# Order of the group-norm halves against the residual and layer-norm steps on the Vector engine in the token-mixer loop

A Trainium2 kernel in raw Bass, reviewed for correctness before it was run.

## The reference

~~~python
import jax, jax.numpy as jnp
from jax import lax
import numpy as np
D_MODEL = 1024
BATCH = 1
SEQ = 2048
DEPTH = 1
D_MIX = D_MODEL
HEAD_DIM = 64
D_A = D_MIX // 4
D_B = D_MIX // 4
D_C = D_MIX // 4
D_D = D_MIX - D_A - D_B - D_C
H_B = D_B // HEAD_DIM
H_C = D_C // HEAD_DIM
CONF_KERNEL = 31
LRU_CONV = 4
LRU_C = 8.0
SHORT_CONV = 3
LORA_W = 32
LORA_A = 32
LORA_G = 64
C_COLS = 3 * D_C + LORA_W + LORA_A + LORA_G
P_IN = 2 * D_A + 2 * D_B + C_COLS + 3 * D_D
RWKV_GN_EPS = 64e-5
N_EXPERTS = 64
TOP_K = 8
N_GROUPS = 8
TOPK_GROUPS = 4
E_PER_GROUP = N_EXPERTS // N_GROUPS
D_EXPERT = 256
D_SHARED = 256
ROUTED_SCALE = 2.5
MOE_BLOCK = 128
ALPHA = (2.0 * DEPTH) ** 0.25
BETA = (8.0 * DEPTH) ** -0.25
LN_EPS = 1e-5
kernel_name = "hybrid_conv_lru_rwkv7_shortconv_moe_deepnorm"
def _layer_norm(x, g, b, eps=LN_EPS):
    xf = x.astype(jnp.float32)
    mu = jnp.mean(xf, -1, keepdims=True)
    var = jnp.mean(jnp.square(xf - mu), -1, keepdims=True)
    return ((xf - mu) * lax.rsqrt(var + eps)).astype(x.dtype) * g + b
def _causal_dwconv(x, w):
    k = w.shape[0]
    return lax.conv_general_dilated(
        x, w[:, None, :].astype(x.dtype), window_strides=(1,), padding=[(k - 1, 0)],
        dimension_numbers=("NWC", "WIO", "NWC"), feature_group_count=x.shape[-1])
def _conformer_conv(pa, conv_a, conv_a_bias, ln_a_g, ln_a_b):
    val, gate = jnp.split(pa, 2, axis=-1)
    hid = val * jax.nn.sigmoid(gate)
    hid = _causal_dwconv(hid, conv_a) + conv_a_bias
    return jax.nn.silu(_layer_norm(hid, ln_a_g, ln_a_b))
def _linear_scan(a, bx):
    def combine(left, right):
        a_l, b_l = left
        a_r, b_r = right
        return a_l * a_r, a_r * b_l + b_r
    _, h = lax.associative_scan(combine, (a, bx), axis=1)
    return h
def _rg_lru(pb, conv_b, conv_b_bias, w_rg, b_rg, w_ig, b_ig, lru_lambda):
    bsz, s, _ = pb.shape
    xb, gb = jnp.split(pb, 2, axis=-1)
    u = _causal_dwconv(xb, conv_b) + conv_b_bias
    uh = u.reshape(bsz, s, H_B, HEAD_DIM)
    r = jax.nn.sigmoid((jnp.einsum("bshd,hde->bshe", uh, w_rg).reshape(bsz, s, D_B) + b_rg).astype(jnp.float32))
    i = jax.nn.sigmoid((jnp.einsum("bshd,hde->bshe", uh, w_ig).reshape(bsz, s, D_B) + b_ig).astype(jnp.float32))
    log_a = -LRU_C * r * jax.nn.softplus(-lru_lambda.astype(jnp.float32))
    a = jnp.exp(log_a)
    mult = jnp.sqrt(-jnp.expm1(2.0 * log_a))
    h = _linear_scan(a, mult * (i * u.astype(jnp.float32)))
    return h.astype(pb.dtype) * jax.nn.gelu(gb, approximate=True)
def _rwkv7_scan(r, decay, k, v, kk, a):
    bsz, _, h, n = r.shape
    def step(state, inp):
        r_t, w_t, k_t, v_t, kk_t, a_t = inp
        s_kk = jnp.einsum("bhij,bhj->bhi", state, kk_t)
        state = (state * w_t[:, :, None, :]
                 - s_kk[..., None] * (kk_t * a_t)[:, :, None, :]
                 + v_t[..., None] * k_t[:, :, None, :])
        return state, jnp.einsum("bhij,bhj->bhi", state, r_t)
    seq_major = tuple(jnp.moveaxis(t, 1, 0) for t in (r, decay, k, v, kk, a))
    state0 = jnp.zeros((bsz, h, n, n), jnp.float32)
    _, y = lax.scan(step, state0, seq_major)
    return jnp.moveaxis(y, 0, 1)
def _rwkv7_mix(pc, mu_c, w0, w_w2, a0, w_a2, w_g2, k_k, k_a, r_k, gn_g, gn_b):
    bsz, s, _ = pc.shape
    f32 = jnp.float32
    prev = jnp.pad(pc, ((0, 0), (1, 0), (0, 0)))[:, :-1]
    xs = pc + (prev - pc) * mu_c
    r, k, v, xw, xa, xg = jnp.split(
        xs, [D_C, 2 * D_C, 3 * D_C, 3 * D_C + LORA_W, 3 * D_C + LORA_W + LORA_A], axis=-1)
    wlog = -jax.nn.softplus(-(w0 + jnp.tanh(xw) @ w_w2).astype(f32)) - 0.5
    decay = jnp.exp(-jnp.exp(wlog))
    a = jax.nn.sigmoid((a0 + xa @ w_a2).astype(f32))
    g = (jax.nn.sigmoid(xg) @ w_g2).astype(f32)
    kf = k.astype(f32)
    kk = (kf * k_k).reshape(bsz, s, H_C, HEAD_DIM)
    kk = kk * lax.rsqrt(jnp.sum(kk * kk, -1, keepdims=True) + 1e-12)
    kf = kf * (1.0 + (a - 1.0) * k_a)
    rh = r.astype(f32).reshape(bsz, s, H_C, HEAD_DIM)
    kh = kf.reshape(bsz, s, H_C, HEAD_DIM)
    vh = v.astype(f32).reshape(bsz, s, H_C, HEAD_DIM)
    y = _rwkv7_scan(rh, decay.reshape(bsz, s, H_C, HEAD_DIM), kh, vh, kk,
                    a.reshape(bsz, s, H_C, HEAD_DIM))
    mu = jnp.mean(y, -1, keepdims=True)
    var = jnp.mean(jnp.square(y - mu), -1, keepdims=True)
    y = ((y - mu) * lax.rsqrt(var + RWKV_GN_EPS)).reshape(bsz, s, D_C) * gn_g + gn_b
    bonus = jnp.sum(rh * kh * r_k, -1, keepdims=True) * vh
    y = (y + bonus.reshape(bsz, s, D_C)) * g
    return y.astype(pc.dtype)
def _short_conv(pd, conv_d):
    gb, gc, hd = jnp.split(pd, 3, axis=-1)
    return gb * _causal_dwconv(gc * hd, conv_d)
def _token_mixers(u, w_in, w_out, conv_a, conv_a_bias, ln_a_g, ln_a_b, conv_b, conv_b_bias,
                  w_rg, b_rg, w_ig, b_ig, lru_lambda, mu_c, w0, w_w2, a0, w_a2, w_g2,
                  k_k, k_a, r_k, gn_g, gn_b, conv_d):
    proj = u @ w_in
    pa, pb, pc, pd = jnp.split(
        proj, [2 * D_A, 2 * D_A + 2 * D_B, 2 * D_A + 2 * D_B + C_COLS], axis=-1)
    y_a = _conformer_conv(pa, conv_a, conv_a_bias, ln_a_g, ln_a_b)
    y_b = _rg_lru(pb, conv_b, conv_b_bias, w_rg, b_rg, w_ig, b_ig, lru_lambda)
    y_c = _rwkv7_mix(pc, mu_c, w0, w_w2, a0, w_a2, w_g2, k_k, k_a, r_k, gn_g, gn_b)
    y_d = _short_conv(pd, conv_d)
    y = jnp.concatenate([y_a, y_b, y_c, y_d], axis=-1)
    return y @ w_out
def _moe_ffn(u, w_router, e_bias, w13, w2, ws13, ws2):
    bsz, s, d = u.shape
    n = bsz * s
    h = u.reshape(n, d)
    scores = jax.nn.sigmoid((h @ w_router).astype(jnp.float32))
    biased = scores + e_bias.astype(jnp.float32)
    grp = biased.reshape(n, N_GROUPS, E_PER_GROUP)
    grp_score = jnp.sum(lax.top_k(grp, 2)[0], axis=-1)
    _, top_grp = lax.top_k(grp_score, TOPK_GROUPS)
    keep = jnp.sum(jax.nn.one_hot(top_grp, N_GROUPS, dtype=jnp.int32), axis=-2) > 0
    masked = jnp.where(jnp.repeat(keep, E_PER_GROUP, axis=-1), biased, -jnp.inf)
    _, idx = lax.top_k(masked, TOP_K)
    wts = jnp.take_along_axis(scores, idx, axis=-1)
    wts = wts / jnp.sum(wts, -1, keepdims=True) * ROUTED_SCALE
    nk = n * TOP_K
    flat_e = idx.reshape(nk)
    flat_w = wts.reshape(nk)
    flat_tok = jnp.arange(nk, dtype=jnp.int32) // TOP_K
    order = jnp.argsort(flat_e)
    se = flat_e[order]
    counts = jnp.bincount(flat_e, length=N_EXPERTS)
    padded = (counts + MOE_BLOCK - 1) // MOE_BLOCK * MOE_BLOCK
    pad_end = jnp.cumsum(padded)
    pad_start = pad_end - padded
    start = jnp.cumsum(counts) - counts
    dest = pad_start[se] + jnp.arange(nk, dtype=jnp.int32) - start[se]
    n_blocks = (nk + N_EXPERTS * (MOE_BLOCK - 1) + MOE_BLOCK - 1) // MOE_BLOCK
    cap = n_blocks * MOE_BLOCK
    buf_tok = jnp.full((cap,), n, jnp.int32).at[dest].set(flat_tok[order])
    buf_w = jnp.zeros((cap,), jnp.float32).at[dest].set(flat_w[order])
    block_start = jnp.arange(n_blocks, dtype=jnp.int32) * MOE_BLOCK
    block_e = jnp.minimum(jnp.searchsorted(pad_end, block_start, side="right"), N_EXPERTS - 1)
    h_pad = jnp.concatenate([h, jnp.zeros((1, d), h.dtype)], axis=0)
    def body(acc, blk):
        tok, wt, e = blk
        xb = jnp.take(h_pad, tok, axis=0)
        gate, up = jnp.split(xb @ w13[e], 2, axis=-1)
        y = (jax.nn.silu(gate) * up) @ w2[e]
        return acc.at[tok].add(y.astype(jnp.float32) * wt[:, None]), None
    acc0 = jnp.zeros((n + 1, d), jnp.float32)
    acc, _ = lax.scan(body, acc0, (buf_tok.reshape(n_blocks, MOE_BLOCK),
                                   buf_w.reshape(n_blocks, MOE_BLOCK), block_e))
    sg, su = jnp.split(h @ ws13, 2, axis=-1)
    shared = (jax.nn.silu(sg) * su) @ ws2
    return (acc[:n].astype(u.dtype) + shared).reshape(bsz, s, d)
def setup_inputs(seed: int = 0) -> dict:
    key = jax.random.key(seed)
    ks = iter(jax.random.split(key, 64))
    L = DEPTH
    def nrm(shape, scale):
        return jax.random.normal(next(ks), shape, jnp.float32) * scale
    def near_one(shape):
        return 1.0 + nrm(shape, 0.02)
    out = {}
    out["x"] = nrm((BATCH, SEQ, D_MODEL), 1.0)
    out["c"] = nrm((BATCH, D_MODEL), 1.0)
    out["w_mod"] = nrm((L, D_MODEL, 6 * D_MODEL), 0.1 * D_MODEL ** -0.5)
    out["b_mod"] = nrm((L, 6 * D_MODEL), 0.01)
    out["w_in"] = nrm((L, D_MODEL, P_IN), D_MODEL ** -0.5)
    out["w_out"] = nrm((L, D_MIX, D_MODEL), BETA * D_MIX ** -0.5)
    out["conv_a"] = nrm((L, CONF_KERNEL, D_A), CONF_KERNEL ** -0.5)
    out["conv_a_bias"] = nrm((L, D_A), 0.01)
    out["ln_a_g"] = near_one((L, D_A))
    out["ln_a_b"] = nrm((L, D_A), 0.01)
    out["conv_b"] = nrm((L, LRU_CONV, D_B), LRU_CONV ** -0.5)
    out["conv_b_bias"] = nrm((L, D_B), 0.01)
    out["w_rg"] = nrm((L, H_B, HEAD_DIM, HEAD_DIM), HEAD_DIM ** -0.5)
    out["b_rg"] = nrm((L, D_B), 0.01)
    out["w_ig"] = nrm((L, H_B, HEAD_DIM, HEAD_DIM), HEAD_DIM ** -0.5)
    out["b_ig"] = nrm((L, D_B), 0.01)
    ua = jax.random.uniform(next(ks), (L, D_B), jnp.float32, 0.9, 0.999)
    sa = ua ** (1.0 / LRU_C)
    out["lru_lambda"] = jnp.log(sa) - jnp.log1p(-sa)
    out["mu_c"] = jax.random.uniform(next(ks), (L, C_COLS), jnp.float32)
    out["w0"] = jax.random.uniform(next(ks), (L, D_C), jnp.float32, -6.5, -1.5)
    out["w_w2"] = nrm((L, LORA_W, D_C), 0.1 * LORA_W ** -0.5)
    out["a0"] = nrm((L, D_C), 0.1)
    out["w_a2"] = nrm((L, LORA_A, D_C), 0.1 * LORA_A ** -0.5)
    out["w_g2"] = nrm((L, LORA_G, D_C), LORA_G ** -0.5)
    out["k_k"] = 0.85 + nrm((L, D_C), 0.02)
    out["k_a"] = near_one((L, D_C))
    out["r_k"] = nrm((L, H_C, HEAD_DIM), 0.1)
    out["gn_g"] = near_one((L, D_C))
    out["gn_b"] = nrm((L, D_C), 0.01)
    out["conv_d"] = nrm((L, SHORT_CONV, D_D), SHORT_CONV ** -0.5)
    out["ln1_g"] = near_one((L, D_MODEL))
    out["ln1_b"] = nrm((L, D_MODEL), 0.01)
    out["w_router"] = nrm((L, D_MODEL, N_EXPERTS), D_MODEL ** -0.5)
    out["e_bias"] = nrm((L, N_EXPERTS), 0.01)
    out["w13"] = nrm((L, N_EXPERTS, D_MODEL, 2 * D_EXPERT), D_MODEL ** -0.5)
    out["w2"] = nrm((L, N_EXPERTS, D_EXPERT, D_MODEL), BETA * D_EXPERT ** -0.5)
    out["ws13"] = nrm((L, D_MODEL, 2 * D_SHARED), D_MODEL ** -0.5)
    out["ws2"] = nrm((L, D_SHARED, D_MODEL), BETA * D_SHARED ** -0.5)
    out["ln2_g"] = near_one((L, D_MODEL))
    out["ln2_b"] = nrm((L, D_MODEL), 0.01)
    return out
def reference(x, c, w_mod, b_mod, w_in, w_out, conv_a, conv_a_bias, ln_a_g, ln_a_b,
              conv_b, conv_b_bias, w_rg, b_rg, w_ig, b_ig, lru_lambda, mu_c, w0, w_w2,
              a0, w_a2, w_g2, k_k, k_a, r_k, gn_g, gn_b, conv_d, ln1_g, ln1_b,
              w_router, e_bias, w13, w2, ws13, ws2, ln2_g, ln2_b):
    c_act = jax.nn.silu(c)
    for l in range(DEPTH):
        mod = (c_act @ w_mod[l] + b_mod[l])[:, None, :]
        sh1, sc1, g1, sh2, sc2, g2 = jnp.split(mod, 6, axis=-1)
        u = x * (1.0 + sc1) + sh1
        mix = _token_mixers(u, w_in[l], w_out[l], conv_a[l], conv_a_bias[l], ln_a_g[l], ln_a_b[l],
                            conv_b[l], conv_b_bias[l], w_rg[l], b_rg[l], w_ig[l], b_ig[l],
                            lru_lambda[l], mu_c[l], w0[l], w_w2[l], a0[l], w_a2[l], w_g2[l],
                            k_k[l], k_a[l], r_k[l], gn_g[l], gn_b[l], conv_d[l])
        x = _layer_norm(ALPHA * x + (1.0 + g1) * mix, ln1_g[l], ln1_b[l])
        u = x * (1.0 + sc2) + sh2
        ffn = _moe_ffn(u, w_router[l], e_bias[l], w13[l], w2[l], ws13[l], ws2[l])
        x = _layer_norm(ALPHA * x + (1.0 + g2) * ffn, ln2_g[l], ln2_b[l])
    return x
_drawn_inputs = setup_inputs
def setup_inputs(seed=0):
    import zlib
    import numpy as np
    out = dict(_drawn_inputs(seed))
    spreads = {}
    factors = {'conv_a_bias': 3.557,
     'ln_a_g': 3.593,
     'ln_a_b': 4.664,
     'b_rg': 36.141,
     'b_ig': 30.557,
     'w_w2': 8.0,
     'k_k': 4.184,
     'k_a': 4.599,
     'gn_g': 4.183,
     'gn_b': 5.845,
     'ln2_g': 7.426,
     'ln2_b': 15.687}
    for name, (base, spread) in spreads.items():
        noise = np.random.default_rng([zlib.crc32(name.encode()), seed]).standard_normal(out[name].shape)
        drawn = base * np.exp(spread * noise) if base else spread * noise
        out[name] = __import__('jax').numpy.asarray(drawn.astype(out[name].dtype))
    for name, factor in factors.items():
        out[name] = (out[name] * factor).astype(out[name].dtype)
    return out
~~~

## The kernel before

This version failed with a data race:

~~~text
RaceCondition: Single-core race (core 0)
WRITE(tmp0) without proper synchronization with prior op READ(tmp0) that updates x1_even_stored to 16, but this WRITE only waited on x1_even_stored >= 0. The prior op is SDMA packets on HWDGE queue of SP (qSPDynamicHW) engines 0,1,2,3,4,5,6,7,8,9,10,11,12,13,14,15 (#31 on engine 0).
Prior Instruction I-569 :  SP DMACopy wait:S[dve_steps]>=254 out=[dt.float32@x1_rows_set:R[SP_tmp_548][[1024, 128], [1, 1024]], R64[SP_bcreg1_lo:SP_bcreg1_hi]] in=[dt.float32@tmp0_set:[[1024, 128], [1, 1024]], R64[SP_bcreg1_lo:SP_bcreg1_hi]] queue=qSPDynamicHW mode=Copy oob_is_err=True cce_op=AluOpType.bypass single_packet=False ant_dge_precooked=True  update:S[x1_even_stored]+=16
Current Instruction I-2537 : DVE TensorTensor wait:S[dve_steps]>=257 out=[dt.float32@tmp0_set+256:[[1024, 128], [512, 2], [1, 256]]] in=[dt.float32@tmp0_set+256:[[1024, 128], [512, 2], [1, 256]], dt.float32@tmp2_set+256:[[1024, 128], [512, 2], [1, 256]]] op=AluOpType.mult  update:S[dve_steps]++1
~~~

Parts that the change does not touch are left out, as marked.

~~~python
from contextlib import ExitStack
import concourse.bass as bass
from concourse import mybir
P = 128
D = 1024
DC = D // P
SEQ = 2048
TB = 512
NTB = SEQ // TB
NCH = TB // P
NPROJ = 2688
NPT = NPROJ // P
GRP = 3
NGRP = NPT // GRP
HALO_A, HALO_B, HALO_D = 30, 3, 2
NE = 64
TOPK = 8
NGR = 8
DE = 256
NBLK = 192
CAP = SEQ
LEVELS = [1, 2, 4, 8, 16, 32, 64]
ALPHA = 2.0 ** 0.25
LN_EPS = 1e-5
GN_EPS = 64e-5
ROUTED_SCALE = 2.5
EM05 = 0.6065306597126334
NEG = -1.0e30
# ... lines 29 to 32 left out
ACT = mybir.ActivationFunctionType
ALU = mybir.AluOpType
AX_X = mybir.AxisListType.X
CV = {}
# ... lines 37 to 40 left out
NCV = sum(w for _, w in CV.values())
# ... lines 42 to 54 left out
def build(nc, t):
    top = ExitStack()
    def dram(name, shape, dt=F32):
        return nc.dram_tensor(name, shape, dt, kind="Internal").ap()
    U2 = dram("u2_rows", (SEQ + P, D))
    X1 = dram("x1_rows", (SEQ, D))
    YACC = dram("y_acc", (SEQ + P, D))
    LISTS = dram("expert_lists", ((NE + 1) * CAP, 2), I32)
# ... lines 63 to 65 left out
    handles = [top.enter_context(nc.semaphore(n)) for n in names]
    span = range(min(h.num for h in handles), max(h.num for h in handles) + 1)
    assert len(span) == len(handles)
    lists_written = top.enter_context(nc.semaphore("lists_written"))
    wout_loaded = top.enter_context(nc.semaphore("wout_loaded"))
# ... lines 71 to 80 left out
    def sb(stack, name, shape, dt=F32):
        return stack.enter_context(nc.sbuf_tensor(name, shape, dt))
    bank = [top.enter_context(nc.psum_tensor(f"bank{i}", [P, 512], F32)) for i in range(8)]
# ... lines 84 to 134 left out
    ARENA = 45 * 256
# ... lines 136 to 156 left out
    MC = 6 * D // 512
# ... lines 158 to 330 left out
    TAIL = list(range(7, NPT))
    EVEN = lambda n: WE if n % 2 == 0 else WO
# ... lines 333 to 336 left out
    with nc.Fori(0, NTB) as it:
      with nc.Block() as block:
# ... lines 339 to 373 left out
        def _(pe):
# ... lines 375 to 529 left out
            OTHERS, RWKV = (0, 1, 2, 3, 6, 7), (4, 5)
# ... lines 531 to 720 left out
                if tt:
                    need(act, SS, tt - 1)
                for n in range(2):
                    do(act.activation(ysh[:, n * 512:(n + 1) * 512], bank[2 + n][:, :], ACT.Copy), ("ysh", tt), wait=False)
        @block.vector
        def _(dve):
            do = stepper(dve, DV)
            v = lambda a: flat(a).rearrange("p (a b) -> p a b", b=P)
            krv = lambda j: kr[:, :, :, j, :].rearrange("p a b c -> p (a b) c")
            for c in range(DC):
                do(dve.tensor_scalar(ut[:, c, :], ut[:, c, :], sccol[:, c:c + 1], shcol[:, c:c + 1], ALU.mult, ALU.add), ("ut", c), wait=False)
            for j in (6, 0, 2, 4):
                m = 1 if j == 6 else 2
                need(dve, AC, ("evac", j + m - 1))
                if j == 6:
                    d = tmp[6][:, 0:1, :]
                else:
                    d = tmp[{0: 0, 2: 1, 4: 2}[j]][:, :, :]
                do(dve.tensor_copy(pclast[:, j:j + m], pc[:, j:j + m, TB]), wait=False)
                do(dve.tensor_tensor(d, pc[:, j:j + m, 0:TB], pc[:, j:j + m, 1:1 + TB], ALU.subtract))
                for i in range(m):
                    x = pc[:, j + i, 1:1 + TB]
                    do(dve.scalar_tensor_tensor(out=x, in0=d[:, i, :], scalar=cvc("mu_c", j + i), in1=x, op0=ALU.mult, op1=ALU.add),
                       ("xs", j + i))
            def gate_a(n):
                need(dve, PE, ("proj", n))
                need(dve, AC, ("evac", n - 1))
                do(dve.tensor_tensor(hid[:, (n - 8) // 2, HALO_A:], bank[n % 4][:, :], ya[:, (n - 8) // 2, :], ALU.mult), ("evac", n), wait=False)
            gate_a(8)
            for ct in range(2):
                do(dve.tensor_scalar(tmp[4][:, ct, :], pc[:, 2 + ct, 1:1 + TB], cvc("k_k", ct), None, ALU.mult))
                do(dve.tensor_tensor(tmp[6][:, ct, :], tmp[4][:, ct, :], tmp[4][:, ct, :], ALU.mult), "kksq")
            gate_a(10)
            for ct in range(2):
                need(dve, AC, ("sig_w", ct))
                do(dve.tensor_tensor_scan(tmp[2][:, ct, :], scan_keep[:, :], tmp[0][:, ct, :], 0.0, ALU.mult, ALU.add))
            mid = v(tmp[2])[:, :, P // 2 - 1:P // 2].to_broadcast([P, 2 * NCH, P])
            do(dve.tensor_tensor(v(tmp[3]), v(tmp[2]), mid, ALU.subtract))
            do(dve.tensor_tensor(flat(tmp[0]), flat(tmp[3]), flat(tmp[0]), ALU.subtract), "csx")
            taps = [(ct, k) for k in range(30, -1, -1) for ct in range(2)]
            tapped = []
            def tap(count):
                for _ in range(count):
                    if not taps:
                        return
                    ct, k = taps.pop(0)
                    if k < 30:
                        dve.wait_ge(DV.sem, tapped.pop(0))
                    a, x = ya[:, ct, :], hid[:, ct, k:k + TB]
                    if k == 30:
                        do(dve.tensor_scalar(a, x, cvc("conv_a", 2 * k + ct), cvc("conv_a_bias", ct), ALU.mult, ALU.add), wait=False)
                    else:
                        do(dve.scalar_tensor_tensor(out=a, in0=x, scalar=cvc("conv_a", 2 * k + ct), in1=a, op0=ALU.mult, op1=ALU.add),
                           "conv_a", wait=False)
                    tapped.append(DV.n)
            need(dve, DV, ("evac", 10))
            tap(22)
            for ct in range(2):
                need(dve, AC, ("knorm", ct))
                do(dve.reciprocal(tmp[6][:, ct, :], tmp[6][:, ct, :]))
            do(dve.tensor_tensor(flat(tmp[4]), flat(tmp[4]), flat(tmp[6]), ALU.mult))
            need(dve, AC, "ex")
            do(dve.tensor_tensor(krv(0), krv(0), v(tmp[4]), ALU.mult), "kp", wait=False)
            need(dve, AC, ("sig_a", 1))
            do(dve.tensor_tensor(flat(tmp[4]), flat(tmp[4]), flat(tmp[1]), ALU.mult))
            need(dve, AC, "ep")
            do(dve.tensor_tensor(flat(bh), flat(tmp[4]), flat(tmp[2]), ALU.mult), wait=False)
            for ct in range(2):
                k, r = pc[:, 2 + ct, 1:1 + TB], pc[:, ct, 1:1 + TB]
                do(dve.tensor_scalar(tmp[6][:, ct, :], tmp[1][:, ct, :], -1.0, cvc("k_a", ct), ALU.add, ALU.mult))
                do(dve.scalar_tensor_tensor(out=k, in0=tmp[6][:, ct, :], scalar=1.0, in1=k, op0=ALU.add, op1=ALU.mult))
                do(dve.tensor_tensor(kh[:, ct, :], k, tmp[2][:, ct, :], ALU.mult), wait=False)
                do(dve.scalar_tensor_tensor(out=tmp[6][:, ct, :], in0=r, scalar=cvc("r_k", ct), in1=k, op0=ALU.mult, op1=ALU.mult), "rkk")
            need(dve, AC, "em")
            do(dve.tensor_tensor(kr[:, :, :, 1, :].rearrange("p a b c -> p a b c"), kr[:, :, :, 1, :],
                                 pc[:, 0:2, 1:1 + TB].rearrange("p a (b c) -> p a b c", c=P), ALU.mult), "rp")
            for ct in range(2):
                need(dve, PE, ("bonus", ct))
                do(dve.tensor_tensor(tmp[1][:, ct, :], bank[6 + ct][:, :], pc[:, 4 + ct, 1:1 + TB], ALU.mult), "bonus", wait=False)
            for ct in range(2):
                need(dve, AC, ("evac", 11 + ct))
                u = tmp[2][:, ct, :]
                do(dve.tensor_scalar(u, xb[:, ct, HALO_B:], cvc("conv_b", 2 * 3 + ct), cvc("conv_b_bias", ct), ALU.mult, ALU.add))
                for k in range(3):
                    do(dve.scalar_tensor_tensor(out=u, in0=xb[:, ct, k:k + TB], scalar=cvc("conv_b", 2 * k + ct), in1=u,
                                                op0=ALU.mult, op1=ALU.add), ("u", ct))
            tap(34)
            for ct in range(2):
                need(dve, PE, ("proj", 19 + ct))
                need(dve, AC, ("evac", 17 + ct))
                x = pd[:, ct, HALO_D:]
                do(dve.tensor_tensor(x, bank[(19 + ct) % 4][:, :], x, ALU.mult), ("evac", 19 + ct))
            need(dve, AC, ("evac", 16))
            for ct in range(2):
                a = tmp[6][:, ct, :]
                do(dve.tensor_scalar(a, pd[:, ct, HALO_D:], cvc("conv_d", 4 + ct), None, ALU.mult))
                for k in range(2):
                    do(dve.scalar_tensor_tensor(out=a, in0=pd[:, ct, k:k + TB], scalar=cvc("conv_d", 2 * k + ct), in1=a,
                                                op0=ALU.mult, op1=ALU.add))
            do(dve.tensor_tensor(flat(yd), flat(yd), flat(tmp[6]), ALU.mult), "yd")
            tap(6)
            def between(w, lv):
                if (w, lv) == (0, 2):
                    need(dve, AC, ("t", 1))
                    do(dve.tensor_scalar(flat(tmp[6]), flat(tmp[3]), 1.0, None, ALU.add))
                    do(dve.reciprocal(tmp[6][:, 0, :], tmp[6][:, 0, :]), wait=False)
                if (w, lv) == (0, 3):
                    do(dve.reciprocal(tmp[6][:, 1, :], tmp[6][:, 1, :]), "recip", wait=False)
                if (w, lv) == (0, 4):
                    do(dve.tensor_tensor(flat(tmp[4]), flat(tmp[4]), flat(tmp[2]), ALU.mult), "gated", wait=False)
                    need(dve, AC, "sqt")
                    need(dve, DV, "recip")
                    do(dve.tensor_scalar(flat(tmp[3]), flat(tmp[6]), 2.0, -1.0, ALU.mult, ALU.add), "decay", wait=False)
                if (w, lv) == (0, 5):
                    do(dve.scalar_tensor_tensor(out=flat(tmp[5]), in0=flat(tmp[5]), scalar=2.0, in1=flat(tmp[6]), op0=ALU.mult, op1=ALU.mult))
                    need(dve, DV, "gated")
                    do(dve.tensor_tensor(flat(tmp[4]), flat(tmp[4]), flat(tmp[5]), ALU.mult), "input", wait=False)
                if (w, lv) in ((0, 6), (1, 1)):
                    ct = w
                    need(dve, DV, "input")
                    need(dve, DV, "decay")
                    do(dve.tensor_tensor_scan(tmp[2][:, ct, :], tmp[3][:, ct, :], tmp[4][:, ct, :], hlast[:, ct:ct + 1], ALU.mult, ALU.add))
                    do(dve.tensor_copy(hlast[:, ct:ct + 1], tmp[2][:, ct, TB - 1:TB]), wait=False)
                if (w, lv) == (1, 2):
                    need(dve, PE, "lam")
                    for ct in range(2):
                        x = ya[:, ct, :]
                        do(dve.scalar_tensor_tensor(out=x, in0=bank[7][:, :], scalar=-1.0 / 256, in1=x, op0=ALU.mult, op1=ALU.add),
                           ("lad", ct), wait=False)
                if (w, lv) == (1, 3):
                    need(dve, AC, ("evac", 14))
                    do(dve.tensor_tensor(flat(yb), flat(yb), flat(tmp[2]), ALU.mult), "yb", wait=False)
                if (w, lv) == (1, 4):
                    need(dve, AC, "las")
                    do(dve.reciprocal(tmp[4][:, 0, :], tmp[4][:, 0, :]), "rlas", wait=False)
                if (w, lv) == (1, 5):
                    need(dve, DV, "rlas")
                    for ct in range(2):
                        do(dve.tensor_tensor(ya[:, ct, :], ya[:, ct, :], tmp[4][:, 0, :], ALU.mult), ("laz", ct), wait=False)
            need(dve, PO, "zero")
            for w in range(2):
                for n in range(8):
                    need(dve, PE, ("g4", w, n))
                    do(dve.copy_predicated(gm[:, n, :], mask_u, bank[4 + n % 4][:, :]), ("gm", w, n), wait=False)
                need(dve, PO, ("em", w, 0))
                idb = ident[:, :].unsqueeze(1).to_broadcast([P, 4, P])
                for cc in range(2):
                    q = slice(4 * cc, 4 * cc + 4)
                    do(dve.tensor_tensor(xt[:, q, :], idb, em[:, q, :], ALU.subtract), ("xt", w, 0, cc), wait=False)
                    need(dve, PE, ("q", w, 0, cc))
                    do(dve.tensor_tensor(xi[:, q, :], idb, bank[3 + cc][:, :].rearrange("p (a b) -> p a b", b=P), ALU.subtract),
                       ("x", w, 0, cc), wait=False)
                for lv in range(1, len(LEVELS)):
                    between(w, lv)
                    for cc in range(2):
                        q = slice(4 * cc, 4 * cc + 4)
                        if lv < len(LEVELS) - 1:
                            need(dve, PE, ("q", w, lv, cc))
                            need(dve, DV, ("x", w, lv - 1, cc))
                            x = xi[:, q, :].rearrange("p a b -> p (a b)")
                            do(dve.tensor_tensor(x, x, bank[3 + cc][:, :], ALU.subtract), ("x", w, lv, cc), wait=False)
                        need(dve, PE, ("qt", w, lv, cc))
                        need(dve, DV, ("xt", w, lv - 1, cc))
                        x = xt[:, q, :].rearrange("p a b -> p (a b)")
                        do(dve.tensor_tensor(x, x, bank[5 + cc][:, :], ALU.subtract), ("xt", w, lv, cc), wait=False)
                need(dve, PE, ("rk", w))
                for cc in range(2):
                    ch = 2 * w + cc
                    do(dve.tensor_tensor(rk[:, 2 * cc:2 * cc + 2, :], bank[3][:, cc * 256:(cc + 1) * 256].rearrange("p (a b) -> p a b", b=P),
                                         kr[:, :, ch, 1, :], ALU.add), ("rk", w), wait=False)
                e2 = eye2[:, :].unsqueeze(1).to_broadcast([P, 4, 64])
                do(dve.tensor_tensor(phi, bank[4][:, 0:256].rearrange("p (a b) -> p a b", b=64), e2, ALU.add), ("phi", w), wait=False)
                need(dve, AC, "dsc")
                for cc in range(2):
                    ch = 2 * w + cc
                    if cc or w:
                        last = (w, cc - 1) if cc else (0, 1)
                        need(dve, PE, ("y", *last))
                        need(dve, DV, ("st", *last))
                    for ct in range(2):
                        do(dve.tensor_scalar(s_in[:, ct, :], state[:, ct, :], dsc[:, ct, ch, 0:1], None, ALU.mult), ("sin", w, cc), wait=False)
                    need(dve, PE, ("st", w, cc))
                    for ct in range(2):
                        do(dve.tensor_scalar(state[:, ct, :], bank[5][:, ct * 64:(ct + 1) * 64], dsc[:, ct, ch, 1:2], None, ALU.mult),
                           ("st", w, cc), wait=False)
            for ct in range(2):
                need(dve, PE, ("gnm", ct))
                x = tmp[0][:, ct, :]
                do(dve.scalar_tensor_tensor(out=x, in0=bank[2 + ct][:, :], scalar=-1.0 / 64, in1=x, op0=ALU.mult, op1=ALU.add), ("gnd", ct))
            def group_norm(half):
                tokens = slice(half * (TB // 2), (half + 1) * (TB // 2))
                x, r = tmp[0][:, :, tokens], tmp[2][:, :, tokens]
                do(dve.reciprocal(r, r))
                do(dve.tensor_tensor(x, x, r, ALU.mult))
                for ct in range(2):
                    do(dve.tensor_scalar(x[:, ct, :], x[:, ct, :], cvc("gn_g", ct), cvc("gn_b", ct), ALU.mult, ALU.add), wait=(ct == 1))
                do(dve.tensor_tensor(x, x, tmp[1][:, :, tokens], ALU.add))
                g = pc[:, 0:2, 1 + half * (TB // 2):1 + (half + 1) * (TB // 2)]
                do(dve.tensor_tensor(g, g, x, ALU.mult), ("yc", half))
            need(dve, AC, ("gns", 1))
            group_norm(0)
            def residual(tt):
                x = x1[tt % 2]
                need(dve, R0 if tt % 2 == 0 else R1, tt)
                if tt >= 2:
                    need(dve, (X0, X1S)[tt % 2], tt - 2)
                for n in range(2):
                    need(dve, PE, ("out", tt, n))
                    ns = slice(n * 512, (n + 1) * 512)
                    do(dve.tensor_tensor(x[:, ns], bank[n][:, :], g1p1[:, ns], ALU.mult), ("outev", tt), wait=(n == 1))
                do(dve.scalar_tensor_tensor(out=x, in0=xr[tt % 2], scalar=ALPHA, in1=x, op0=ALU.mult, op1=ALU.add), ("res", tt))
            def normalise(tt):
                x = x1[tt % 2]
                st = small[:, 46:58]
                mv = small[:, 40:42]
                for n in range(2):
                    do(dve.bn_stats(st[:, 6 * n:6 * n + 6], x[:, n * 512:(n + 1) * 512]), wait=(n == 1))
                do(dve.bn_aggr(mv, st), ("var", tt))
                need(dve, AC, ("std", tt))
                do(dve.reciprocal(small[:, 44:45], small[:, 44:45]))
                do(dve.tensor_scalar(x, x, mv[:, 0:1], small[:, 44:45], ALU.subtract, ALU.mult))
                do(dve.tensor_tensor(x, x, ln1g[:, :], ALU.mult))
                do(dve.tensor_tensor(x, x, ln1b[:, :], ALU.add), ("x1", tt))
                if tt:
                    need(dve, ST, ("u2", tt - 1))
                    need(dve, PE, ("u2t", tt - 1, 1))
                do(dve.tensor_tensor(u2, x, sc2p1[:, :], ALU.mult))
                do(dve.tensor_tensor(u2, u2, sh2r[:, :], ALU.add), ("u2", tt))
            residual(0)
            normalise(0)
            group_norm(1)
            for tt in range(NCH):
                if tt + 1 < NCH:
                    residual(tt + 1)
                    normalise(tt + 1)
                need(dve, AC, ("silu", tt))
                do(dve.tensor_tensor(hs, hs, bank[5][:, 256:512], ALU.mult), ("hs", tt), wait=False)
                need(dve, AC, ("score", tt))
                sc, bi = rt[:, 0:64], rt[:, 64:128]
                sel, g8 = rt[:, 128:192], rt[:, 192:256]
                gs, top, rep, keep = rt[:, 256:268], rt[:, 268:276], rt[:, 276:288], rt[:, 288:296]
                msk, slots, best, w8 = rt[:, 296:360], rt[:, 360:424], rt[:, 424:432], rt[:, 432:440]
                ssum, slf, idf = rt[:, 440:441], rt[:, 448:456], rt[:, 456:464]
                g3 = lambda a: a.rearrange("p (g e) -> p g e", e=8)
                do(dve.tensor_tensor(bi, sc, ebias[:, :], ALU.add))
                for g in range(NGR):
                    do(dve.max(g8[:, 8 * g:8 * g + 8], bi[:, 8 * g:8 * g + 8]), wait=(g == NGR - 1))
                do(dve.memset(gs[:, 8:12], 1.0e30), wait=False)
                do(dve.tensor_tensor(gs[:, 0:8], g3(g8)[:, :, 0], g3(g8)[:, :, 1], ALU.add))
                do(dve.max(top, gs))
                do(dve.match_replace(rep, top, gs, NEG))
                do(dve.tensor_scalar(keep, rep[:, 0:8], NEG, None, ALU.is_equal))
                kb = keep.unsqueeze(2).to_broadcast([P, NGR, 8])
                do(dve.tensor_tensor(g3(msk), g3(bi), kb, ALU.mult))
                do(dve.tensor_scalar(keep, keep, -NEG, NEG, ALU.mult, ALU.add))
                do(dve.tensor_tensor(g3(msk), g3(msk), kb, ALU.add))
                do(dve.max(best, msk))
                do(dve.match_replace(sel, best, msk, -NEG))
                do(dve.tensor_scalar(sel, sel, -NEG, None, ALU.is_equal), ("sel", tt))
                do(dve.max_index(idx8[:, :], best, msk))
                do(dve.tensor_copy(idf, idx8[:, :]))
                oh = flat(tmp[4])[:, 0:512].rearrange("p (j e) -> p j e", e=NE)
                pr = flat(tmp[4])[:, 512:1024].rearrange("p (j e) -> p j e", e=NE)
                do(dve.tensor_tensor(oh, iota_e[:, :, :], idf.unsqueeze(2).to_broadcast([P, TOPK, NE]), ALU.is_equal))
                do(dve.tensor_tensor(pr, oh, sc.unsqueeze(1).to_broadcast([P, TOPK, NE]), ALU.mult))
                do(dve.tensor_reduce(w8, pr, AX_X, ALU.add))
                do(dve.tensor_reduce(ssum, w8, AX_X, ALU.add))
                do(dve.reciprocal(ssum, ssum))
                need(dve, PE, ("rank", tt))
                do(dve.scalar_tensor_tensor(out=slots, in0=iota_e[:, 0, :], scalar=float(CAP), in1=bank[7][:, 0:NE],
                                            op0=ALU.mult, op1=ALU.add))
                do(dve.tensor_tensor(cum_sel[:, :], cum_sel[:, :], sel, ALU.add), ("cum", tt), wait=False)
                do(dve.tensor_tensor(pr, oh, slots.unsqueeze(1).to_broadcast([P, TOPK, NE]), ALU.mult))
                do(dve.tensor_reduce(slf, pr, AX_X, ALU.add))
                dve.wait_ge(lists_written, it * (16 * TOPK * NCH) + 16 * TOPK * (tt + 1))
                do(dve.tensor_copy(slot[:, :], slf), wait=False)
                do(dve.tensor_scalar(tw[:, :, 1].bitcast(F32), w8, ssum, ROUTED_SCALE, ALU.mult, ALU.mult), ("routed", tt), wait=False)
        @block.gpsimd
        def _(pool):
            do = stepper(pool, PO)
            write_entries(pool)
            need(pool, PE, ("proj", NPT - 1))
            need(pool, DV, ("ut", DC - 1))
            do(pool.memset(gm, 0.0), "zero")
            for w in range(2):
                need(pool, DV, ("gm", w, 7))
                for lv in range(len(LEVELS)):
                    if lv:
                        need(pool, PE, ("p", w, lv - 1, 1) if lv > 1 else ("q", w, 0, 1))
                    if lv == 1:
                        need(pool, DV, ("xt", w, 0, 1))
                    do(pool.tensor_tensor(em, gm[:, :, 0:P], levm[:, lv, :].unsqueeze(1).to_broadcast([P, 8, P]), ALU.mult),
                       ("em", w, lv), wait=False)
            need(pool, DV, "conv_a")
            do(pool.tensor_copy(hid[:, :, 0:HALO_A], hid[:, :, TB:TB + HALO_A]), wait=False)
            do(pool.tensor_copy(xb[:, :, 0:HALO_B], xb[:, :, TB:TB + HALO_B]), wait=False)
            do(pool.tensor_copy(pd[:, :, 0:HALO_D], pd[:, :, TB:TB + HALO_D]), wait=False)
            do(pool.tensor_copy(pc[:, :, 0], pclast[:, :]), wait=False)
            for tt in range(NCH):
                need(pool, DV, ("routed", tt))
                do(pool.tensor_copy(tw[:, :, 0], tok_id[:, bass.ds(it * NCH + tt, 1)].to_broadcast([P, TOPK])))
                if tt + 1 < NCH:
                    write_entries(pool)
      nc.all_engine_barrier(sems_to_clear=span)
    with nc.Block() as block:
        @block.gpsimd
        def _(pool):
            write_entries(pool)
            pool.wait_ge(lists_written, 16 * TOPK * (NTB * NCH + 1))
            pool.drain()
    mix.close()
    PE, AC, DV, PO, XL, WE, WO, PL, R0, R1, SL, ST, SS, X0, X1S = stage("tables")
    moe = ExitStack()
    NEED, SPLIT_A, SPLIT_B = range(3)
    NTAB = NBLK + 2
    tab = sb(moe, "tab", [1, NTAB, 3], I32)
    turn_e = sb(moe, "turn_e", [1, NE], I32)
    used = sb(moe, "used", [1, 4], I32)
    LST = NBLK + 4
    list_tok = sb(moe, "list_tok", [P, LST], I32)
    list_w = sb(moe, "list_w", [P, NTAB])
    small_t = ExitStack()
    nb = sb(small_t, "nb", [NE, 8])
    nbi = sb(small_t, "nbi", [NE, 2], I32)
    iob = sb(small_t, "iob", [NE, NTAB])
    ioe = sb(small_t, "ioe", [NE, 1])
    cmp = sb(small_t, "cmp", [NE, NTAB])
    hot = sb(small_t, "hot", [NE, NE])
    r = [sb(small_t, f"row{i}", [1, NTAB]) for i in range(6)]
    urow = sb(small_t, "urow", [1, 2])
    GROUPS = [(0, P), (P, NTAB - P)]
    lidx = sb(small_t, "lidx", [P, 2], I32)
    by_block = sb(small_t, "by_block", [P, 2, P, 2], I32)
    tok_f = sb(small_t, "tok_f", [P, 2, P])
    lists_read = top.enter_context(nc.semaphore("lists_read"))
    with nc.Block() as block:
        @block.tensor
        def _(pe):
            def mark(mm, key):
                mm.then_inc(PE.sem, PE.mark(key))
            mark(pe.matmul(bank[0][0:NE, 0:1], cum_sel[:, :], ones[:, 0:1], start=True, stop=True), "count")
            need(pe, DV, "has")
            mark(pe.matmul(bank[1][0:NE, 0:1], maskf[0:NE, P:P + NE], nb[:, 0:1], start=True, stop=True), "end")
            mark(pe.matmul(bank[2][0:NE, 0:1], maskf[0:NE, 0:NE], nb[:, 2:3], start=True, stop=True), "turn")
            mark(pe.matmul(bank[5][0:1, 0:1], nb[:, 0:1], ones[0:NE, 0:1], start=True, stop=True), "blocks")
            mark(pe.matmul(bank[5][0:1, 8:9], nb[:, 2:3], ones[0:NE, 0:1], start=True, stop=True), "turns")
            need(pe, DV, "hot")
            mark(pe.matmul(bank[7][0:1, 0:NE], ioe[:, :], hot[:, :], start=True, stop=True), "turn_e")
            mark(pe.matmul(bank[3][0:1, 0:NTAB], ones[0:NE, 0:1], cmp[:, :], start=True, stop=True), "e")
            mark(pe.matmul(bank[4][0:1, 0:NTAB], nb[:, 0:1], cmp[:, :], start=True, stop=True), "s")
            mark(pe.matmul(bank[6][0:1, 0:NTAB], nb[:, 2:3], cmp[:, :], start=True, stop=True), "o")
            need(pe, DV, "row")
            for g, (o, w) in enumerate(GROUPS):
                mm = pe.matmul(bank[0][0:w, g:g + 1], r[1][:, o:o + w], ones[0:1, 0:1], start=True, stop=True)
            mark(mm, "row")
            need(pe, DV, "tok_f")
            for g, (o, w) in enumerate(GROUPS):
                pe.transpose(bank[1][:, o:o + w], tok_f[0:w, g, :], ident[0:w, 0:w])
                mm = pe.transpose(bank[2][:, o:o + w], by_block[0:w, g, :, 1].bitcast(F32), ident[0:w, 0:w])
            mark(mm, "lists")
        @block.gpsimd
        def _(pool):
            do = stepper(pool, PO)
            do(pool.iota(iob[:, :], pattern=[[1, NTAB]], base=0, channel_multiplier=0, allow_small_or_imprecise_dtypes=True))
            do(pool.iota(ioe[:, :], pattern=[[1, 1]], base=0, channel_multiplier=1, allow_small_or_imprecise_dtypes=True), "iota")
            do(pool.memset(list_tok[:, NTAB:LST], 0), "past")
            need(pool, DV, "lidx")
            blocks = LISTS.rearrange("(r n) c -> r (n c)", n=P)
            for g, (o, w) in enumerate(GROUPS):
                pool.indirect_dma_start(out=by_block[0:w, g, :, :].rearrange("p n c -> p (n c)"), out_offset=None, in_=blocks,
                                        in_offset=bass.IndirectOffsetOnAxis(ap=lidx[0:w, g:g + 1], axis=0)).then_inc(lists_read, 16)
        @block.vector
        def _(dve):
            do = stepper(dve, DV)
            need(dve, PE, "count")
            do(dve.tensor_scalar(nbi[:, 0:1], bank[0][0:NE, 0:1], float(P - 1), None, ALU.add))
            do(dve.tensor_scalar(nbi[:, 1:2], nbi[:, 0:1], 7, None, ALU.arith_shift_right))
            do(dve.tensor_copy(nb[:, 0:1], nbi[:, 1:2]))
            do(dve.tensor_scalar(nb[:, 2:3], nb[:, 0:1], 1.0, None, ALU.min), "has")
            need(dve, PE, "end")
            do(dve.tensor_copy(nb[:, 1:2], bank[1][0:NE, 0:1]))
            need(dve, PO, "iota")
            do(dve.tensor_scalar(cmp[:, :], iob[:, :], nb[:, 1:2], None, ALU.is_ge), "cmp")
            need(dve, PE, "turn")
            do(dve.tensor_copy(nb[:, 3:4], bank[2][0:NE, 0:1]))
            do(dve.tensor_scalar(hot[:, :], iob[:, 0:NE], nb[:, 3:4], nb[:, 2:3], ALU.is_equal, ALU.mult), "hot")
            need(dve, PE, "turns")
            do(dve.tensor_copy(urow[:, 0:1], bank[5][0:1, 0:1]))
            do(dve.tensor_copy(urow[:, 1:2], bank[5][0:1, 8:9]))
            do(dve.tensor_copy(used[:, 0:2], urow[:, :]))
            need(dve, PE, "o")
            do(dve.tensor_tensor(r[0][:, :], iob[0:1, :], bank[4][0:1, 0:NTAB], ALU.subtract))
            do(dve.tensor_scalar(r[1][:, :], bank[3][0:1, 0:NTAB], float(CAP // P), None, ALU.mult))
            do(dve.tensor_tensor(r[1][:, :], r[0][:, :], r[1][:, :], ALU.add))
            do(dve.tensor_scalar(r[1][:, :], r[1][:, :], float(NE * CAP // P), None, ALU.min), "row")
            need(dve, PE, "row")
            for g, (o, w) in enumerate(GROUPS):
                do(dve.tensor_copy(lidx[0:w, g:g + 1], bank[0][0:w, g:g + 1]), "lidx")
            do(dve.tensor_scalar(urow[:, 1:2], urow[:, 1:2], -1.0, None, ALU.add))
            do(dve.tensor_scalar(r[2][:, :], bank[6][0:1, 0:NTAB], urow[:, 1:2], None, ALU.min))
            do(dve.tensor_scalar(r[5][:, :], r[2][:, :], urow[:, 1:2], None, ALU.is_lt))
            do(dve.tensor_scalar(r[2][:, :], r[2][:, :], 1.0, None, ALU.add))
            do(dve.tensor_copy(tab[:, :, NEED], r[2][:, :]))
            do(dve.tensor_tensor(r[5][:, :], r[5][:, :], r[2][:, :], ALU.mult))
            do(dve.tensor_scalar(r[4][:, :], r[0][:, :], 0.0, None, ALU.is_equal))
            do(dve.tensor_tensor(tab[:, :, SPLIT_A], r[4][:, :], r[5][:, :], ALU.mult))
            do(dve.tensor_scalar(r[0][:, :], r[0][:, :], 1.0, None, ALU.is_equal))
            do(dve.tensor_tensor(r[4][:, 0:NTAB - 1], r[4][:, 0:NTAB - 1], r[4][:, 1:NTAB], ALU.mult))
            do(dve.tensor_tensor(r[4][:, :], r[4][:, :], r[0][:, :], ALU.add))
            do(dve.tensor_tensor(tab[:, :, SPLIT_B], r[4][:, :], r[5][:, :], ALU.mult))
            need(dve, PE, "turn_e")
            do(dve.tensor_copy(turn_e[:, :], bank[7][0:1, 0:NE]))
            dve.wait_ge(lists_read, 32)
            for g, (o, w) in enumerate(GROUPS):
                do(dve.tensor_copy(tok_f[0:w, g, :], by_block[0:w, g, :, 0]), "tok_f")
            need(dve, PE, "lists")
            do(dve.tensor_copy(list_tok[:, 0:NTAB], bank[1][:, 0:NTAB]), wait=False)
            do(dve.tensor_copy(list_w[:, :], bank[2][:, 0:NTAB]))
    nc.all_engine_barrier(sems_to_clear=span)
    small_t.close()
    raw13 = sb(moe, "raw13", [P, 2, DC * 512])
    raw2 = sb(moe, "raw2", [P, 2, 2 * D])
    w13p = [sb(moe, f"w13_{n}", [P, 2 * DC, 512], F32R) for n in ("high", "low")]
    w2p = [sb(moe, f"w2_{n}", [P, 2 * 2, D], F32R) for n in ("high", "low")]
    xg = [sb(moe, f"xg{i}", [P, D]) for i in range(2)]
    xt_p = [[sb(moe, f"xt{i}_{n}", [P, DC, P], F32R) for n in ("high", "low")] for i in range(2)]
    hm = [sb(moe, f"hm{i}", [P, DE]) for i in range(2)]
    ht_p = [[sb(moe, f"ht{i}_{n}", [P, DE], F32R) for n in ("high", "low")] for i in range(2)]
    yo = [sb(moe, f"yo{i}", [P, D]) for i in range(2)]
    gidx = [sb(moe, f"gidx{i}", [P, 2], I32) for i in range(2)]
    sidx = [sb(moe, f"sidx{i}", [P, 2], I32) for i in range(2)]
    zero = sb(moe, "zero", [P, 1], I32)
    PARTS = ((0, 0), (0, 1), (1, 0))
    def sem(name):
        return top.enter_context(nc.semaphore(name))
# ... lines 1156 to 1178 left out
    NPAIR = NBLK // 2
    PIECES = 4
    HALVES = (range(0, 2), range(2, 4))
    HB = (4, 7)
# ... lines 1183 to 1438 left out
    NT = SEQ // P
# ... lines 1440 to 1532 left out
_CHANNEL = [n for n in CV]
_TILES = [8, 9, 10, 11, 12, 13, 14, 2, 0, 3, 1, 4, 5, 6, 7, 15, 16, 17, 18, 19, 20]
def kernel(**inputs):
# ... lines 1536 to 1553 left out
    for Count.final in (False, True):
        nc = _bacc.Bacc("TRN2", target_bir_lowering=False, num_devices=1)
        t = {k[3:]: nc.dram_tensor(k, a.shape, _mybir.dt.from_np(a.dtype), kind="ExternalInput").ap() for k, a in arrays.items()}
        t["out"] = nc.dram_tensor("out_rows", (SEQ, D), F32, kind="ExternalOutput").ap()
# ... lines 1558 to 1561 left out
~~~

## The change

The RWKV group norm is computed in two token halves, so that the output projection can start on the first half once `("yc", 0)` is marked. This version runs both halves back to back before the first residual and layer-norm tile. The tile `x1[0]`, which shares storage with `tmp[0]`, is then written only after the group norm has finished with that storage. Semaphore labels and per-half waits stay as they were.

~~~diff
--- before.py
+++ after.py
@@ -917,9 +917,10 @@
                 do(dve.tensor_tensor(x, x, tmp[1][:, :, tokens], ALU.add))
                 g = pc[:, 0:2, 1 + half * (TB // 2):1 + (half + 1) * (TB // 2)]
                 do(dve.tensor_tensor(g, g, x, ALU.mult), ("yc", half))
             need(dve, AC, ("gns", 1))
-            group_norm(0)
+            for half in range(2):
+                group_norm(half)
             def residual(tt):
                 x = x1[tt % 2]
                 need(dve, R0 if tt % 2 == 0 else R1, tt)
                 if tt >= 2:
@@ -947,9 +948,8 @@
                 do(dve.tensor_tensor(u2, x, sc2p1[:, :], ALU.mult))
                 do(dve.tensor_tensor(u2, u2, sh2r[:, :], ALU.add), ("u2", tt))
             residual(0)
             normalise(0)
-            group_norm(1)
             for tt in range(NCH):
                 if tt + 1 < NCH:
                     residual(tt + 1)
                     normalise(tt + 1)
~~~

## The check

The check is the build for the chip, then a run in the instruction-level simulator with its race detector on. The run must end, and the outputs must be finite and agree with the reference within bounds. The ways it can end:

A. it passes
B. a data race: two accesses to the same memory (SBUF, PSUM or DRAM) that nothing orders, a PSUM bank conflict among them
C. a semaphore race: a wait that different increments can meet, or an increment or clear that is not ordered with a wait and can change what the wait sees
D. deadlock or hang: instructions wait on each other for ever, whether the build finds the cycle, the simulator stops, or the run times out
E. NaN or inf turns up in an output or on the way
F. wrong values: finite, but they differ from the reference by more than the check allows
G. a read of memory that was never written or still holds another tile's data, or an access out of bounds
H. the build refuses the kernel: no space, an operand or instruction that the hardware rules do not allow, or a check of the builder such as low-precision accumulation
I. the chip stops the program with an error

## The review, before the run

**The race that was reported.** The message shows the `x1_rows` store reading all 1024 columns of `tmp0`, so `x1[0]` is `tmp[0]`. The old order ran `residual(0)`, `normalise(0)`, `group_norm(1)`. The store started at step 254, `("x1", 0)`. Steps 255 and 256 made `u2`, and step 257 was the reciprocal of half 1. The multiply at 258 then wrote `tmp0+256` under the store. The old order also let `residual(0)` overwrite half 1 before it was normalised, so its values were wrong as well.

In the new order, both `do(dve.tensor_tensor(x, x, r, ALU.mult))` calls come before `residual(0)`. No DVE write to `tmp[0]` follows `("x1", 0)` until `residual(2)`, which has `need(dve, (X0, X1S)[tt % 2], tt - 2)`. This closes the pair in the message.

**Inputs of the earlier half 1.**
- `tmp[0]` comes from DVE's own `("gnd", ct)`.
- `tmp[2]` is covered by `need(dve, AC, ("gns", 1))`, the last of that label whether it counts channels or halves.
- `tmp[1]` is DVE's own bonus product.
- The gate in `pc[:, 0:2]` needs the same Scalar progress as half 0, which is read after the same wait.
- `residual(0)` and `normalise(0)` wait for R0, `("out", 0, n)` and `("std", 0)`. None of these visibly produces anything that half 1 reads.

**Ordering inside DVE.** The Trainium skill's VectorE page says the pipeline drain does not make a same-engine read-after-write safe. Here each dependent step keeps the default `wait`. The one `wait=(ct == 1)` covers two disjoint channel slices and is followed by a wait on the later count.

**PE against `pc`.** The projection of tile 0 may run during half 1. Tile 0 reads pc columns 1 to 128, while half 1 writes 257 to 512, so the bytes are disjoint. Banks 0 and 1 are shared by all output tiles, so tile 1 has to follow `("outev", 0)`. That count is now later than `("yc", 1)`, so tiles 2 and 3 cannot read half 1 early.

**PSUM.** `group_norm` touches no bank. The `gnd` reads of banks 2 and 3 finish before it. Overlapping half 1 with PE writes to banks 0 and 1 adds no collision.

**Deadlock and counts.** `group_norm` contains no `need`, so moving it earlier adds no wait on another engine. The number of DVE increments per trip is unchanged. Only the value behind `("yc", 1)` falls, and builds are repeated over `Count.final`, which suggests that labels are resolved from a first pass. The barrier with `sems_to_clear=span` still ends each trip.

**Least trusted place: the other late aliases.** `xr`, `x1[1]`, `u2` and `ysh` probably reuse `tmp` storage, and their declarations and the SP code are left out. If the load of `xr[0]` were released by `("yc", 0)` into `tmp[1]` or `tmp[2]`, it would now overlap half 1. Previously `need(dve, R0 ...)` happened to order that load before half 1.

Two observations speak against this. The old run got past R0 before `("yc", 1)`, so that load does not wait for half 1 and probably targets storage that is dead earlier. The old run also passed the reciprocal write of `tmp[2]` at step 257 without a report, although the tile-2 reload of `xr[0]` could already have been released by `("res", 0)`. This evidence is good but not complete for `tmp[2]`, and it says nothing about `tmp[1]`.

`x1[1]` and `u2` are first written by DVE after both halves, so program order with the default `wait` protects them. A Scalar write tied to a token tile follows `u2`, which is also later now.

**Later trips and the MoE stage.** The old run stopped in the first trip, so this log proves nothing beyond it. The next trip's first write of `tmp[0]` relies on the last store being waited for before the barrier, in code that is not shown. The change touches none of that.

**Numerics and shapes.** The arithmetic and slices are identical, and each half is normalised exactly once from intact data.

Chances: A 0.75, B 0.12, C 0.02, D 0.02, E 0.01, F 0.05, G 0.01, H 0.01, I 0.01.

Forecast: A

## The result

The version passed the check.

## Why

The pass rests mainly on who owns the storage `tmp[0]`. The race report names `tmp0` as the source of the 1024-column store to `x1_rows`. So the tile `x1[0]`, used by `residual(0)` and `normalise(0)`, occupies the bytes where the group norm keeps its input.

**The reported pair.** The store waited for `S[dve_steps]>=254`. In the old code order, step 254 is `("x1", 0)`, and steps 255 and 256 are the two `u2` operations. Step 257 is half 1's `do(dve.reciprocal(r, r))`. The reported multiply waits for 257 and writes `tmp0_set+256` as two runs of 256, which is half 1 of both channel tiles. Nothing made it wait for the store.

The change puts `for half in range(2):` with `group_norm(half)` before `residual(0)`. Every group-norm access to `tmp[0]` now precedes the first write of `x1[0]` in the Vector engine's own stream. The store, which comes after `("x1", 0)`, follows them all.

**The next use of the tile.** After `("x1", 0)` the next visible Vector write to `tmp[0]` is in `residual(2)`. There `need(dve, (X0, X1S)[tt % 2], tt - 2)` waits for the store of tile 0.

**The values.** In the old order `residual(0)` wrote all 1024 columns of `x1[0]` in two slices of 512. That destroyed half 1 of the group-norm input before `group_norm(1)` read it. The earlier run stopped on the race, so its values were never compared. Now each half is normalised once from intact input, and the passing run agrees with the reference.

**Slips that would break it (not run).**
- Placing `group_norm(1)` between `residual(0)` and `normalise(0)` would remove the overlap with the store. Half 1 would still be overwritten, and the later multiply would damage the residual tile.
- Keeping the old order and adding a wait for the store before `group_norm(1)` would also silence the race report and still give wrong values.

**Operands of half 1.** `need(dve, AC, ("gns", 1))` stands before both halves. Inside `group_norm` the dependent steps keep the stepper's default wait. The one `wait=(ct == 1)` covers two disjoint channel slices.

**Progress.** `group_norm` contains no `need`, so moving it adds no wait on another engine. The wait for `("out", 0, n)` in `residual(0)` still follows `("yc", 0)`. It now also follows `("yc", 1)`, which needs nothing from the residual. The run ended.

**What the evidence does not settle.** The declarations of `xr`, `x1[1]`, `u2` and `ysh`, and the code that issues the stores and reloads, are left out. The pass shows that no overlap there failed the check, but not which line orders each pair. The cost of delaying the first residual behind half 1 is not shown either.

## On a chip

Nothing shown is a run on a chip. The Trainium skill's VectorE page says the pipeline drain does not protect a same-engine read-after-write, so on silicon the chain inside `group_norm` depends on the waits that the stepper adds by default. The stepper's code is left out; in the race report, the multiply does carry such a wait, `S[dve_steps]>=257`.

## The review in hindsight

The forecast was right. Two steps decided it. Reading the source operand of the `x1_rows` store identified `x1[0]` with `tmp[0]`. Counting Vector steps 254 to 258 against the two waits in the report identified the late writer with half 1. The review also saw that the old order destroyed half 1's input, so a wait alone could not have repaired it. It then found the next writer of `tmp[0]` and the line that holds it back.

One supporting statement went further than the log. "The old run stopped in the first trip" is likely, since each trip issues the same unordered pair, but it is not counted out from the log. The loop ends each trip with `nc.all_engine_barrier(sems_to_clear=span)`, and if these semaphores lie in `span`, the printed values repeat in every trip.

The argument that the write of `tmp[2]` at step 257 passed "without a report" is weak. That run ended at the very next Vector step, and no line shows that a reload of `xr[0]` was already in flight. The review did call this evidence incomplete. This point does not affect the outcome.

## What to carry to other kernels

When a race report shows two names sharing one buffer, list the old owner's remaining reads as well as its writes before choosing a repair. A wait can order the reported pair and still leave a read of data that the new owner has already overwritten. When work is split into parts and interleaved with a later stage, check that the later stage's first write covers no bytes that an unfinished part still needs. After reordering, follow the buffer to its next writer and find the line that waits for the outstanding DMA.
